# A change to a kernel

A Trainium2 kernel in raw Bass. Each change is traced through the code before it is run; then its result is given, and at the end why.

## The inputs

From the reference program:

~~~python
D_MODEL = 1024
BATCH = 1
SEQ = 1024
DEPTH = 1
HEAD_DIM = 64
N_Q_HEADS = D_MODEL // HEAD_DIM
N_KV_HEADS = 2
GQA_GROUP = N_Q_HEADS // N_KV_HEADS
WINDOW = 128
ATTN_WIDTH = N_Q_HEADS * HEAD_DIM
KV_WIDTH = N_KV_HEADS * HEAD_DIM
N_BUCKETS = 32
MAX_DISTANCE = 128
SGU_WIDTH = D_MODEL
SGU_GROUPS = 8
SGU_GROUP_DIM = SGU_WIDTH // SGU_GROUPS
CHUNK = 128
N_BRANCHES = 2
EPS = 1e-6
NEG_INF = -1e30
SPLITS = (ATTN_WIDTH, KV_WIDTH, KV_WIDTH, ATTN_WIDTH, SGU_WIDTH, SGU_WIDTH, SGU_WIDTH, D_MODEL, D_MODEL)
IN_COLS = 2 * ATTN_WIDTH + 2 * KV_WIDTH + 3 * SGU_WIDTH + N_BRANCHES * D_MODEL
kernel_name = "hybrid_swa_sink_gmlp_gated_block"
_drawn_inputs = setup_inputs
def setup_inputs(seed: int = 0) -> dict:
    key = jax.random.key(seed)
    ks = jax.random.split(key, 16)
    f32 = jnp.float32
    nrm = lambda k, shape, s: jax.random.normal(k, shape, f32) * s
    return {
        "x": nrm(ks[0], (BATCH, SEQ, D_MODEL), 1.0),
        "rel_bias": nrm(ks[1], (N_BUCKETS, N_Q_HEADS), 0.5),
        "pre_norm": 1.0 + nrm(ks[2], (DEPTH, D_MODEL), 0.05),
        "post_norm": 1.0 + nrm(ks[3], (DEPTH, D_MODEL), 0.05),
        "w_in": nrm(ks[4], (DEPTH, D_MODEL, IN_COLS), D_MODEL ** -0.5),
        "sinks": nrm(ks[5], (DEPTH, N_Q_HEADS), 0.5),
        "sgu_ln_g": 1.0 + nrm(ks[6], (DEPTH, SGU_WIDTH), 0.05),
        "sgu_ln_b": nrm(ks[7], (DEPTH, SGU_WIDTH), 0.02),
        "w_spatial": nrm(ks[8], (DEPTH, SGU_GROUPS, CHUNK, CHUNK), CHUNK ** -0.5),
        "b_spatial": 1.0 + nrm(ks[9], (DEPTH, SGU_GROUPS, CHUNK), 0.1),
        "w_branch_a": nrm(ks[10], (DEPTH, ATTN_WIDTH, D_MODEL), ATTN_WIDTH ** -0.5),
        "w_branch_b": nrm(ks[11], (DEPTH, SGU_WIDTH, D_MODEL), SGU_WIDTH ** -0.5),
        "w_out": nrm(ks[12], (DEPTH, D_MODEL, D_MODEL), D_MODEL ** -0.5),
    }
def setup_inputs(seed=0):
    import zlib
    import numpy as np
    out = dict(_drawn_inputs(seed))
    spreads = {}
    factors = {'sinks': 8.0, 'sgu_ln_g': 2.929, 'sgu_ln_b': 7.314}
    for name, (base, spread) in spreads.items():
        noise = np.random.default_rng([zlib.crc32(name.encode()), seed]).standard_normal(out[name].shape)
        drawn = base * np.exp(spread * noise) if base else spread * noise
        out[name] = __import__('jax').numpy.asarray(drawn.astype(out[name].dtype))
    for name, factor in factors.items():
        out[name] = (out[name] * factor).astype(out[name].dtype)
    return out
~~~

## The kernel

This version passes the check below. Parts that the changes do not touch are left out, as marked.

~~~python
import numpy as np
import concourse.bass as bass
from concourse import mybir
from contextlib import ExitStack
P = 128
D_MODEL = 1024
SEQ = 1024
HEAD_DIM = 64
N_HEADS = D_MODEL // HEAD_DIM
N_KV = 2
KT = D_MODEL // P
NT = SEQ // P
HALF = 512
N_BUCKETS = 32
MAX_DISTANCE = 128
WINDOW = 128
EPS = 1e-6
NEG_INF = -1e30
PAIRS = N_HEADS // 2
PAIRS_PER_KV = PAIRS // N_KV
Q_COL = 0
K_COL = Q_COL + D_MODEL
V_COL = K_COL + N_KV * HEAD_DIM
GA_COL = V_COL + N_KV * HEAD_DIM
U_COL = GA_COL + D_MODEL
VB_COL = U_COL + D_MODEL
GB_COL = VB_COL + D_MODEL
MGA_COL = GB_COL + D_MODEL
MGB_COL = MGA_COL + D_MODEL
N_U = NT
N_MB = N_U + 2 * KT
N_KVU = N_MB + 2 * KT
N_ATT = N_KVU + 2
N_YA = N_ATT + 3 * PAIRS
N_OUT = N_YA + KT
BIAS_ROW = 3 * P
def bucket_runs():
    dist = np.arange(WINDOW)
    exact = N_BUCKETS // 2
    large = exact + (np.log(np.maximum(dist, exact) / exact)
                     / np.log(MAX_DISTANCE / exact) * (N_BUCKETS - exact)).astype(np.int32)
    bucket = np.where(dist < exact, dist, np.minimum(large, N_BUCKETS - 1))
    return [(int(b), int(np.argmax(bucket == b)), int(np.sum(bucket <= b))) for b in np.unique(bucket)]
class Chain:
    def __init__(self, eng, sem):
        self.eng, self.sem, self.base, self.k = eng, sem, 0, 0
    def link(self, ins):
        self.k += 1
        ins.then_inc(self.sem, 1)
        self.eng.wait_ge(self.sem, self.base + self.k)
    def at(self, base):
        self.base, self.k = base, 0
def build(nc, x, rel_bias, pre_norm, post_norm, w_in, sinks, sgu_ln_g, sgu_ln_b,
# ... lines 54 to 57 left out
    ACT = mybir.ActivationFunctionType
    ALU = mybir.AluOpType
# ... lines 60 to 63 left out
    mix_d = nc.dram_tensor("mix_d", [KT, P, SEQ], f32)
    acc_d = nc.dram_tensor("acc_d", [KT, P, SEQ], f32)
    sig_d = nc.dram_tensor("sig_d", [KT, P, SEQ], f32)
    bias_d = nc.dram_tensor("bias_d", [N_HEADS, BIAS_ROW], f32)
    skew_d = nc.dram_tensor("skew_d", [N_HEADS, P, BIAS_ROW], f32)
    with ExitStack() as ctx:
        def sb(name, shape, dt=f32, scope=ctx):
            return scope.enter_context(nc.sbuf_tensor(name, shape, dt))
        def sem(name):
            return ctx.enter_context(nc.semaphore(name))
# ... lines 74 to 80 left out
        buf_t = sb("buf_t", [P, SEQ])
        buf_a = sb("buf_a", [P, SEQ])
        buf_b = sb("buf_b", [P, SEQ])
# ... lines 84 to 120 left out
            pt_hi = sb("pt_hi", [P, 512], f32r, s1)
# ... lines 122 to 129 left out
        acc = [ctx.enter_context(nc.psum_tensor(f"acc{b}", [P, 1024], f32)) for b in range(2)]
        ps_t = ctx.enter_context(nc.psum_tensor("ps_t", [P, 1024], f32))
        ps_m = ctx.enter_context(nc.psum_tensor("ps_m", [P, 1024], f32))
        ps_s, ps_p = ps_t[:, 0:512], ps_t[:, 512:1024]
        raw_in = [sem(f"raw_in{b}") for b in range(2)]
        hi_done, lo_done = sem("hi_done"), sem("lo_done")
        unit_done = sem("unit_done")
        acc_free = [sem(f"acc_free{b}") for b in range(2)]
# ... lines 138 to 153 left out
        ghi_ok, g_ready = sem("ghi_ok"), sem("g_ready")
        mtan_ok, acc_ok, spill_out = sem("mtan_ok"), sem("acc_ok"), sem("spill_out")
# ... lines 156 to 158 left out
        q_hi_ok, q_ok = sem("q_hi_ok"), sem("q_ok")
        scores_ok, scores_used, max_ok, exp_ok, inv_ok, prob_ok = (
            sem("scores_ok"), sem("scores_used"), sem("max_ok"), sem("exp_ok"), sem("inv_ok"), sem("prob_ok"))
        pt_done, pth_ok, ptl_ok, pv_done = sem("pt_done"), sem("pth_ok"), sem("ptl_ok"), sem("pv_done")
        otmp_ok, oadd_ok, gtan_ok, gate_ok, og_ok = (
            sem("otmp_ok"), sem("oadd_ok"), sem("gtan_ok"), sem("gate_ok"), sem("og_ok"))
# ... lines 165 to 172 left out
        def stand_alone(eng):
            eng.sem_inc(waited, 1)
        def tile(buf, i, n=SEQ):
            return buf[:, bass.ds(i * n, n)]
        def col3(buf, i):
            return buf[:, :].rearrange("p (k s) -> p k s", k=KT)[:, :, bass.ds(i * P, P)]
        def k3(buf):
            return buf[:, :].rearrange("p (k s) -> p k s", k=KT)
        land = (raw[0], raw[1], buf_t, buf_a)
        def half(c, i=0, s=0):
            return c // 2 + (s // 2) * i if s else c // 2
        @block.sync
        def _(sp):
            def load_raw(n, b, src, col):
                sp.wait_ge(hi_done, n - 1)
                stand_alone(sp)
                sp.wait_ge(lo_done, n - 1)
                stand_alone(sp)
                sp.dma_start(raw[b][:, :].rearrange("p (k c) -> p k c", c=P),
                             src[:, :, bass.ds(col, P)]).then_inc(raw_in[b], 16)
            def load_x(t, b):
                sp.dma_start(x_b[b][:, :], x[0, bass.ds(t * P, P), :]).then_inc(x_in[b], 16)
            def load_vb(k):
                if k >= 4:
                    sp.wait_ge(hi_done, k - 3)
                    sp.wait_ge(lo_done, k - 3)
                sp.dma_start(land[k % 4][:, :], w_in_t[:, k, VB_COL:VB_COL + D_MODEL]).then_inc(vb_in[k % 4], 16)
            def copy_h(t, b):
                sp.wait_ge(hs_lo, t + 1)
                stand_alone(sp)
                for src, dst in ((w_hi[b], ht_hi), (w_lo[b], ht_lo)):
                    sp.dma_start(col3(dst, t).bitcast(f32), k3(src).bitcast(f32)).then_inc(ht_in[b], 16)
# ... lines 205 to 220 left out
            def spill_mix(t, b):
                sp.wait_ge(mix_ok, t + 1)
                stand_alone(sp)
                sp.dma_start(mix_d[:, :, bass.ds(t * P, P)].rearrange("g p s -> p g s"),
                             mix_b[b][:, :].rearrange("p (g s) -> p g s", g=KT)).then_inc(mix_out[b], 16)
            def next_x(t, b):
                sp.wait_ge(tr_done, t)
                load_x(t, b)
                copy_h(t - 2, b)
# ... lines 230 to 244 left out
            def load_mix(g):
                sp.dma_start(buf_b[:, :], mix_d[bass.ds(g, 1), :, :].rearrange("a p s -> p (a s)")).then_inc(mix_in, 16)
# ... lines 247 to 268 left out
            def load_pair(p, i, r, last):
                    n = N_ATT + 3 * r + 6 * i
                    load_raw(n + 1, 1 - r, w_in_t, GA_COL + p * P)
                    load_raw(n + 2, r, w_in_t, MGA_COL + p * P)
                    sp.wait_ge(scores_used, 8 * p + 1)
                    sp.dma_start(bias_t[:, :].rearrange("p (h j) -> p h j", h=2),
                                 bass.AP(skew_d, p * (2 * P * BIAS_ROW) + (P - 1),
                                         [[BIAS_ROW - 1, P], [P * BIAS_ROW, 2], [1, 2 * P]])).then_inc(bias_in, 16)
                    if not last:
                        load_raw(n + 3, 1 - r, w_in_t, Q_COL + (p + 1) * P)
# ... lines 279 to 294 left out
            def load_res(t, b):
                sp.dma_start(x_r[b][:, :], x[0, bass.ds(t * P, P), :]).then_inc(xr_in[b], 16)
            def store(t, b):
                sp.wait_ge(y_ok, t + 1)
                sp.dma_start(out[0, bass.ds(t * P, P), :], (buf_a, buf_b)[b][:, :]).then_inc(y_out[b], 16)
# ... lines 300 to 310 left out
        def _(pe):
            def products(b, lh, ll, rh, rl):
                ops = []
                for k in range(KT):
                    for l, r, kind in ((lh, rh, 0), (lh, rl, 1), (ll, rh, 2)):
                        for hf in range(2):
                            ops.append((acc[b][:, hf * HALF:(hf + 1) * HALF], l[:, k * P:(k + 1) * P],
                                        r[:, k * SEQ + hf * HALF:k * SEQ + (hf + 1) * HALF],
                                        k == 0 and kind == 0, k == KT - 1 and kind == 2))
                return ops
            def run(ops):
                last = None
                for o, l, r, a, z in ops:
                    last = nc.tensor.matmul(o, l, r, start=a, stop=z, skip_group_check=True)
                return last
            def start_unit(n, hn, b):
                pe.wait_ge(lo_done, n + 1)
                pe.wait_ge(acc_free[b], hn)
            def unit(n, hn, b, rh, rl):
                start_unit(n, hn, b)
                run(products(b, w_hi[b], w_lo[b], rh, rl)).then_inc(unit_done, 1)
            def transpose_h(t, b):
                pe.wait_ge(h_ok, t + 1)
                for k in range(KT):
                    last = nc.tensor.transpose(ps_t[:, k * P:(k + 1) * P], x_b[b][:, k * P:(k + 1) * P], ident[:, :])
                last.then_inc(tr_done, 1)
            def mix(t):
                pe.wait_ge(vnl_ok, t + 1)
                for g in range(KT):
                    c = slice(g * P, (g + 1) * P)
                    nc.tensor.matmul(ps_m[:, c], vn_hi[:, c], ws_hi[:, c], start=True, stop=False, skip_group_check=True)
                    nc.tensor.matmul(ps_m[:, c], vn_hi[:, c], ws_lo[:, c], start=False, stop=False, skip_group_check=True)
                    last = nc.tensor.matmul(ps_m[:, c], vn_lo[:, c], ws_hi[:, c], start=False, stop=True, skip_group_check=True)
                last.then_inc(mix_done, 1)
            def vb_unit(t, b, more=True):
                pe.wait_ge(hs_lo, t + 1)
                ops = products(b, w_hi[b], w_lo[b], g_hi, g_lo)
                if more:
                    run(ops[:20])
                    transpose_h(t + 1, 1 - b)
                    ops = ops[20:]
                run(ops).then_inc(unit_done, 1)
# ... lines 353 to 395 left out
            def pair(kv, p, i, c, r, final=False):
                q_rows = half(c, i, 6) + 1
                def scores(blk):
                    s = 8 * p + blk
                    if blk == 0:
                        pe.wait_ge(acc_free[r], q_rows)
                    pe.wait_ge(scores_used, s + 1)
                    lo = P if blk == 0 else 0
                    kc = kv * SEQ + (blk - 1) * P
                    for h in range(2):
                        for kbuf, a in ((k_hi, True), (k_lo, False)):
                            last = nc.tensor.matmul(ps_s[:, h * 256 + lo:(h + 1) * 256], q_st[h][:, blk * P:(blk + 1) * P],
                                                    kbuf[:, kc + lo:kc + 256], start=a, stop=not a, skip_group_check=True)
                    last.then_inc(scores_ok, 1)
                def transpose_p(blk):
                    s = 8 * p + blk
                    pe.wait_ge(prob_ok, s + 1)
                    if blk > 0:
                        pe.wait_ge(ptl_ok, s)
                    for h in range(2):
                        for kb in ((1,) if blk == 0 else (0, 1)):
                            c0 = (2 * h + kb) * P
                            last = nc.tensor.transpose(ps_p[:, c0:c0 + P], prob[blk % 3][:, c0:c0 + P], ident[:, :])
                    last.then_inc(pt_done, 1)
                def values(blk):
                    s = 8 * p + blk
                    pe.wait_ge(ptl_ok, s + 1)
                    if blk in (4, 6):
                        pe.wait_ge(oadd_ok, 4 * p + blk // 2 - 1)
                    heads = lambda t, c0: t.rearrange("p (h c) -> p h c", h=2)[:, :, c0:c0 + P]
                    o = heads(ps_m[:, (blk // 2 % 2) * 512:(blk // 2 % 2 + 1) * 512], (blk % 2) * P)
                    kbs = (1,) if blk == 0 else (0, 1)
                    for kb in kbs:
                        v0 = (kv * NT + blk - 1 + kb) * P
                        for pt in (pt_hi, pt_lo):
                            last = nc.tensor.matmul(o, v_st[:, v0:v0 + P], heads(pt[:, :], kb * P),
                                                    start=(kb == kbs[0] and pt is pt_hi),
                                                    stop=(kb == 1 and pt is pt_lo), skip_group_check=True)
                    if blk % 2:
                        last.then_inc(pv_done, 1)
                n0 = c + 6 * i
                def start_ya(j):
                    start_unit(N_YA + j, half(N_YA), j)
                    if j == 0:
                        pe.wait_ge(g_ready, 2 * KT - 1)
                ops_a = products(1 - r, w_hi[1 - r], w_lo[1 - r], ht_hi, ht_lo)
                ops_m = products(r, w_hi[r], w_lo[r], ht_hi, ht_lo)
                beside = [(lambda: start_unit(n0 + 1, half(c + 1, i, 6), 1 - r), ops_a, True),
                          (lambda: start_unit(n0 + 2, half(c + 2, i, 6), r), ops_m, True)]
                if final:
                    ya = [products(j, w_hi[j], w_lo[j], g_hi, g_lo) for j in range(2)]
                    beside += [(lambda: start_ya(0), ya[0][:-6], False), (lambda: start_ya(1), ya[1][:-6], False)]
                    at = [12 + 10 * k for k in range(11)]
                else:
                    beside.append((lambda: start_unit(n0 + 3, half(c + 3, i, 6), 1 - r), ops_a, True))
                    at = [16 + 12 * k for k in range(11)]
                m = 0
                for start, ops, ends in beside:
                    start()
                    for n, op in enumerate(ops):
                        if m in at:
                            k = at.index(m)
                            if k < 8:
                                scores(k)
                            if 3 <= k:
                                values(k - 3)
                            if 2 <= k < 10:
                                transpose_p(k - 2)
                        last = run([op])
                        m += 1
                    if ends:
                        last.then_inc(unit_done, 1)
                if final:
                    pe.wait_ge(g_ready, 2 * KT)
                    for j in range(2):
                        run(ya[j][-6:]).then_inc(unit_done, 1)
            pe.wait_ge(klo_ok, 1)
            with pe.Fori(0, PAIRS_PER_KV // 2) as i:
# ... lines 474 to 496 left out
            def out_start(t, i, b):
                pe.wait_ge(mt_hi, t + 2)
                pe.wait_ge(mt_lo, t + 2)
                pe.wait_ge(acc_free[b], half(N_OUT, i, 2))
            pe.wait_ge(mt_hi, 1)
            pe.wait_ge(mt_lo, 1)
            pe.wait_ge(acc_free[0], half(N_OUT))
            out_half(0, 0, 0, True)
            out_start(1, 0, 1)
            out_half(1, 1, 0)
            out_half(0, 0, 1, True).then_inc(unit_done, 1)
            out_half(1, 1, 1).then_inc(unit_done, 1)
            with pe.Fori(1, NT // 2) as i:
                for b in range(2):
# ... lines 511 to 514 left out
        def _(act):
            def split_hi(n, hn, b, dst=None):
                act.wait_ge(raw_in[b], 16 * (hn + 1 - N_U // 2))
                act.wait_ge(unit_done, n - 1)
                nc.scalar.activation(w_hi[b][:, :] if dst is None else dst, raw[b][:, :], ACT.Copy).then_inc(hi_done, 1)
            def vb_hi(k):
                act.wait_ge(vb_in[k % 4], 16 * (k // 4 + 1))
                nc.scalar.activation(tile(g_hi, k), land[k % 4][:, :], ACT.Copy).then_inc(hi_done, 1)
            def square_x(t, ht, b):
                act.wait_ge(x_in[b], 16 * (ht + 1))
                nc.scalar.activation(junk[:, :], x_b[b][:, :], ACT.Square, accum_out=ssq[:, b:b + 1]).then_inc(ssq_ok, 1)
            def h_hi(t, n_tr, b):
                act.wait_ge(tr_done, n_tr)
                nc.scalar.activation(w_hi[b][:, :], ps_t[:, :], ACT.Copy).then_inc(hs_hi, 1)
            def gelu_v(t, b):
                act.wait_ge(unit_done, t + 1)
                nc.scalar.activation(buf_a[:, :], acc[b][:, :], ACT.Gelu).then_inc(acc_free[b], 1)
            def vn_split(t):
                act.wait_ge(vn_ok, t + 1)
                nc.scalar.activation(vn_hi[:, :], buf_a[:, :], ACT.Copy).then_inc(vnh_ok, 1)
# ... lines 535 to 571 left out
            with act.Fori(0, KT) as g:
                n = N_U + 2 * g
                act.wait_ge(unit_done, n + 1)
                nc.scalar.activation(buf_a[:, :], acc[0][:, :], ACT.Gelu).then_inc(acc_free[0], 1)
                split_hi(n + 2, half(N_U + 2, g, 2), 0)
                act.wait_ge(unit_done, n + 2)
                act.wait_ge(um_ok, g + 1)
                nc.scalar.activation(buf_t[:, :], acc[1][:, :], ACT.Tanh, scale=0.5).then_inc(gate_t_ok, 1)
                split_hi(n + 3, half(N_U + 3, g, 2), 1)
                act.wait_ge(prod_ok, g + 1)
                nc.scalar.activation(tile(g_hi, g), buf_t[:, :], ACT.Copy).then_inc(ghi_ok, 1)
            act.wait_ge(g_ready, KT)
            with act.Fori(0, KT) as j:
                n = N_MB + 2 * j
                act.wait_ge(unit_done, n + 1)
                act.wait_ge(acc_free[1], half(N_MB, j, 2))
                nc.scalar.activation(buf_t[:, :], acc[0][:, :], ACT.Tanh, scale=0.5).then_inc(acc_free[0], 1)
                split_hi(n + 2, half(N_MB + 2, j, 2), 0)
                split_hi(n + 3, half(N_MB + 3, j, 2), 1)
                act.wait_ge(acc_free[1], half(N_MB + 2, j, 2))
                act.dma_start(acc_d[bass.ds(j, 1), :, :].rearrange("a p s -> p (a s)"), buf_a[:, :]).then_inc(spill_out, 16)
            act.wait_ge(unit_done, N_KVU + 1)
            act.wait_ge(spill_out, 16 * (1 + KT))
            nc.scalar.activation(buf_a[:, :], acc[0][:, :], ACT.Copy).then_inc(acc_free[0], 1)
            split_hi(N_ATT, half(N_ATT), 0)
            act.wait_ge(acc_free[0], half(N_KVU) + 1)
            for kv in range(N_KV):
                rows = slice(kv * HEAD_DIM, (kv + 1) * HEAD_DIM)
                for hf in range(2):
                    last = nc.scalar.activation(k_hi[hf * HEAD_DIM:(hf + 1) * HEAD_DIM, kv * SEQ:(kv + 1) * SEQ],
                                                buf_a[rows, :], ACT.Copy)
            last.then_inc(khi_ok, 1)
            act.wait_ge(unit_done, N_KVU + 2)
            nc.scalar.activation(buf_b[:, :], acc[1][:, :], ACT.Copy).then_inc(acc_free[1], 1)
            split_hi(N_ATT + 1, half(N_ATT + 1), 1)
            def q_split(p, n0, hn, r):
                act.wait_ge(unit_done, n0 + 1)
                nc.scalar.activation(q_st[0][0:64, :], acc[r][0:64, :], ACT.Copy)
                nc.scalar.activation(q_st[1][64:128, :], acc[r][64:128, :], ACT.Copy).then_inc(q_hi_ok, 1)
                split_hi(n0 + 2, hn, r)
            q_split(0, N_ATT, half(N_ATT + 2), 0)
            act.wait_ge(vt_done, 1)
            for kv in range(N_KV):
                last = nc.scalar.activation(
                    v_st[:, :].rearrange("p (v t x d) -> p v t x d", v=N_KV, t=NT, x=2)[:, kv, :, 0, :],
                    ps_m[:, :].rearrange("p (t v d) -> p t v d", t=NT, v=N_KV)[:, :, kv, :], ACT.Copy)
            last.then_inc(vhi_ok, 1)
            def pair(p, i, c, r, final=False):
                n0 = c + 6 * i
                for k in range(12):
                    if k < 8:
                        s = 8 * p + k
                        lo = P if k == 0 else 0
                        act.wait_ge(max_ok, s + 1)
                        for h in range(2):
                            w = prob[k % 3][:, h * 256 + lo:(h + 1) * 256]
                            nc.scalar.activation(w, w, ACT.Exp, bias=neg_max[:, 2 * k + h:2 * k + h + 1],
                                                 accum_out=row_sum[:, 2 * k + h:2 * k + h + 1])
                        nc.scalar.activation(sink_e[:, 2 * k:2 * k + 2], sink_d[:, 2 * k:2 * k + 2], ACT.Exp).then_inc(exp_ok, 1)
                    if 2 <= k < 10:
                        s = 8 * p + k - 2
                        act.wait_ge(pt_done, s + 1)
                        if k == 2:
                            last = nc.scalar.activation(pt_hi[:, :].rearrange("p (h c) -> p h c", h=2)[:, :, P:256],
                                                        ps_p.rearrange("p (h c) -> p h c", h=2)[:, :, P:256], ACT.Copy)
                        else:
                            last = nc.scalar.activation(pt_hi[:, :], ps_p, ACT.Copy)
                        last.then_inc(pth_ok, 1)
                    if k >= 5 and k % 2:
                        g = (k - 5) // 2
                        gg = 4 * p + g
                        act.wait_ge(pv_done, gg + 1)
                        if g >= 2:
                            act.wait_ge(oadd_ok, gg - 1)
                        o = ps_m[:, (g % 2) * 512:(g % 2 + 1) * 512]
                        nc.scalar.activation(o_tmp[g % 2][0:64, :], o[64:128, 0:256], ACT.Copy)
                        nc.scalar.activation(o_tmp[g % 2][64:128, :], o[0:64, 256:512], ACT.Copy).then_inc(otmp_ok, 1)
                    if k == 2:
                        act.wait_ge(unit_done, n0 + 2)
                        act.wait_ge(spill_out, 16 * (1 + KT) + 16 * p)
                        nc.scalar.activation(buf_t[:, :], acc[1 - r][:, :], ACT.Tanh, scale=0.5).then_inc(gtan_ok, 1)
                        split_hi(n0 + 3, half(c + 3, i, 6), 1 - r)
                    if k == (8 if final else 6):
                        act.wait_ge(unit_done, n0 + 3)
                        act.wait_ge(acc_free[1 - r], half(c + 1, i, 6) + 1)
                        nc.scalar.activation(buf_t[:, :], acc[r][:, :], ACT.Tanh, scale=0.5).then_inc(acc_free[r], 1)
                        split_hi(n0 + 4, half(c + 4, i, 6), r)
                if not final:
                    q_split(p + 1, n0 + 3, half(c + 5, i, 6), 1 - r)
                act.wait_ge(og_ok, p + 1)
                nc.scalar.activation(tile(g_hi, p), buf_b[:, :], ACT.Copy).then_inc(ghi_ok, 1)
                act.wait_ge(siga_ok, p + 1)
                act.dma_start(sig_d[bass.ds(p, 1), :, :].rearrange("a p s -> p (a s)"), buf_t[:, :]).then_inc(spill_out, 16)
            with act.Fori(0, PAIRS // 2 - 1) as i:
                for r in range(2):
# ... lines 667 to 669 left out
            def load_merge(j):
                act.dma_start(buf_t[:, :], sig_d[bass.ds(j, 1), :, :].rearrange("a p s -> p (a s)")).then_inc(sigr_in, 16)
                act.dma_start(buf_a[:, :], acc_d[bass.ds(j, 1), :, :].rearrange("a p s -> p (a s)")).then_inc(accr_in, 16)
            def merged_hi(j):
                act.wait_ge(mrg_ok, j + 1)
                nc.scalar.activation(tile(ht_hi, j), buf_b[:, :], ACT.Copy).then_inc(mhi_ok, 1)
            act.wait_ge(spill_out, 16 * (1 + KT + PAIRS))
            act.wait_ge(g_ready, 2 * KT)
            load_merge(0)
            with act.Fori(0, KT // 2 - 1) as i:
                for b in range(2):
                    j = 2 * i + b
                    split_hi(N_YA + b + 2 + 2 * i, half(N_YA + 2, i, 2), b)
                    merged_hi(j)
                    act.wait_ge(g_ready, 2 * KT + j + 1)
                    load_merge(j + 1)
            def split_out(s):
                r = N_OUT + s
                act.wait_ge(raw_in[r % 2], 16 * (r // 2 + 1 - N_U // 2))
                if s >= 4:
                    act.wait_ge(unit_done, N_OUT)
                nc.scalar.activation(tile(wo_hi if s < 4 else g_hi, s % 4), raw[r % 2][:, :], ACT.Copy).then_inc(hi_done, 1)
            def tile_hi(t, b, k0=0, k1=KT):
                act.wait_ge(unit_done, N_OUT + t - 1)
                nc.scalar.activation(w_hi[b][:, k0 * P:k1 * P].rearrange("p (k s) -> p k s", k=k1 - k0),
                                     ht_hi[:, :].bitcast(f32).rearrange("p (k s) -> p k s", k=KT)[:, k0:k1, bass.ds(t * P, P)],
                                     ACT.Copy).then_inc(mt_hi, 1)
            split_out(0)
            split_out(1)
            merged_hi(KT - 2)
            act.wait_ge(g_ready, 3 * KT - 1)
            load_merge(KT - 1)
            split_out(2)
# ... lines 703 to 706 left out
            def square_out(t, b):
                if isinstance(t, int):
                    act.wait_ge(osq_ok, t)
                else:
                    act.wait_ge(mt_hi, t + 3)
                act.wait_ge(unit_done, N_OUT + t + 1)
                nc.scalar.activation(junk[:, :], acc[b][:, :], ACT.Square, accum_out=ssq[:, b:b + 1]).then_inc(osq_ok, 1)
# ... lines 714 to 725 left out
        def _(pool):
            def split_lo(n, b):
                pool.wait_ge(hi_done, n + 1)
                nc.gpsimd.tensor_tensor(w_lo[b][:, :], raw[b][:, :], w_hi[b][:, :].bitcast(f32), ALU.subtract).then_inc(lo_done, 1)
            def split_lo_to(n, b, dst, hi):
                pool.wait_ge(hi_done, n + 1)
                nc.gpsimd.tensor_tensor(dst, raw[b][:, :], hi.bitcast(f32), ALU.subtract).then_inc(lo_done, 1)
            def rsqrt_h(t, b):
                pool.wait_ge(msq_ok, t + 1)
                nc.gpsimd.tensor_tensor(rstd[:, b:b + 1], msq[:, b:b + 1], neg_half[:, :], ALU.pow).then_inc(rstd_ok, 1)
            def rsqrt_ln(t):
                pool.wait_ge(var_ok, t + 1)
                nc.gpsimd.tensor_tensor(ln_rstd[:, :], var_eps[:, :], neg_half[:, :], ALU.pow).then_inc(lnr_ok, 1)
            def vn_low(t):
                pool.wait_ge(vnh_ok, t + 1)
                nc.gpsimd.tensor_tensor(vn_lo[:, :], buf_a[:, :], vn_hi[:, :].bitcast(f32), ALU.subtract).then_inc(vnl_ok, 1)
# ... lines 742 to 778 left out
            def pair(p, i, c, r, final=False):
                n0 = c + 6 * i
                for k in range(8):
                    s = 8 * p + k
                    lo = P if k == 0 else 0
                    pool.wait_ge(inv_ok, s + 1)
                    stand_alone(pool)
                    for h in range(2):
                        w = prob[k % 3][:, h * 256 + lo:(h + 1) * 256]
                        last = nc.gpsimd.tensor_scalar(w, w, inv_den[:, 2 * k + h:2 * k + h + 1], 0.5, ALU.mult, ALU.mult)
                    last.then_inc(prob_ok, 1)
                    if k == 2:
                        split_lo(n0 + 3, 1 - r)
                    if k == (7 if final else 6):
                        pool.wait_ge(acc_free[r], half(c + 2, i, 6) + 1)
                        stand_alone(pool)
                        nc.gpsimd.tensor_scalar(buf_t[:, :], buf_t[:, :], 0.5, 0.5, ALU.mult, ALU.add).then_inc(siga_ok, 1)
                        split_lo(n0 + 4, r)
                pool.wait_ge(oadd_ok, 4 * p + 4)
                nc.gpsimd.tensor_tensor(buf_b[:, :], buf_b[:, :], buf_a[:, :], ALU.mult).then_inc(og_ok, 1)
                pool.wait_ge(ghi_ok, KT + p + 1)
                nc.gpsimd.tensor_tensor(tile(g_lo, p), buf_b[:, :], tile(g_hi, p).bitcast(f32), ALU.subtract).then_inc(g_ready, 1)
                if not final:
                    split_lo(n0 + 5, 1 - r)
# ... lines 803 to 810 left out
            def split_out(s):
                r = N_OUT + s
                if s < 4:
                    split_lo_to(r, r % 2, tile(wo_lo, s), tile(wo_hi, s))
                else:
                    split_lo_to(r, r % 2, tile(g_hi, s), tile(g_hi, s - 4))
            for s in range(4):
                split_out(s)
            def rsqrt_out(t, b):
                pool.wait_ge(oms_ok, t + 1)
                nc.gpsimd.tensor_tensor(rstd[:, b:b + 1], msq[:, b:b + 1], neg_half[:, :], ALU.pow).then_inc(ors_ok, 1)
# ... lines 822 to 827 left out
        def _(dve):
            own = Chain(dve, dve_own)
            def mean_sq(t, b):
                dve.wait_ge(ssq_ok, t + 1)
                nc.vector.tensor_scalar(msq[:, b:b + 1], ssq[:, b:b + 1], 1.0 / D_MODEL, EPS, ALU.mult, ALU.add).then_inc(msq_ok, 1)
            def norm_h(t, b):
                dve.wait_ge(rstd_ok, t + 1)
                nc.vector.scalar_tensor_tensor(out=x_b[b][:, :], in0=x_b[b][:, :], scalar=rstd[:, b:b + 1],
                                               in1=pre_b[:, :], op0=ALU.mult, op1=ALU.mult).then_inc(h_ok, 1)
            def h_lo(t, b):
                dve.wait_ge(hs_hi, t + 1)
                nc.vector.tensor_tensor(w_lo[b][:, :], ps_t[:, :], w_hi[b][:, :].bitcast(f32), ALU.subtract).then_inc(hs_lo, 1)
            def mix_read(t, ht, b):
                dve.wait_ge(mix_done, t + 1)
                dve.wait_ge(mix_out[b], 16 * (ht + 1))
                nc.vector.tensor_tensor(mix_b[b][:, :], ps_m[:, :], bs_b[:, :], ALU.add).then_inc(mix_ok, 1)
# ... lines 844 to 856 left out
            LN_LINKS = 4
            def vb_lo(k):
                dve.wait_ge(hi_done, k + 1)
                nc.vector.tensor_tensor(tile(g_lo, k), land[k % 4][:, :], tile(g_hi, k).bitcast(f32), ALU.subtract).then_inc(lo_done, 1)
# ... lines 861 to 891 left out
            with dve.Fori(0, KT) as g:
                dve.wait_ge(acc_free[0], half(N_U + 2, g, 2))
                dve.wait_ge(mix_in, 16 * (g + 1))
                nc.vector.tensor_tensor(buf_a[:, :], buf_a[:, :], buf_b[:, :], ALU.mult).then_inc(um_ok, 1)
                dve.wait_ge(gate_t_ok, g + 1)
                nc.vector.scalar_tensor_tensor(out=buf_t[:, :], in0=buf_t[:, :], scalar=1.0, in1=acc[1][:, :],
                                               op0=ALU.add, op1=ALU.mult).then_inc(acc_free[1], 1)
                dve.wait_ge(um_ok, g + 1)
                dve.wait_ge(acc_free[1], half(N_U + 2, g, 2))
                nc.vector.scalar_tensor_tensor(out=buf_t[:, :], in0=buf_t[:, :], scalar=0.5, in1=buf_a[:, :],
                                               op0=ALU.mult, op1=ALU.mult).then_inc(prod_ok, 1)
                dve.wait_ge(prod_ok, g + 1)
                dve.wait_ge(ghi_ok, g + 1)
                nc.vector.tensor_tensor(tile(g_lo, g), buf_t[:, :], tile(g_hi, g).bitcast(f32), ALU.subtract).then_inc(g_ready, 1)
            base = own.base + own.k
            with dve.Fori(0, KT) as j:
                own.at(base + j)
                dve.wait_ge(acc_free[0], half(N_MB + 2, j, 2))
                own.link(nc.vector.tensor_scalar(buf_t[:, :], buf_t[:, :], 0.5, 0.5, ALU.mult, ALU.add))
                dve.wait_ge(unit_done, N_MB + 2 + 2 * j)
                dve.wait_ge(spill_out, 16 * (j + 1))
                nc.vector.tensor_tensor(buf_a[:, :], acc[1][:, :], buf_t[:, :], ALU.mult).then_inc(acc_free[1], 1)
            base = base + KT
            dve.wait_ge(khi_ok, 1)
# ... lines 916 to 923 left out
            v5 = v_st[:, :].rearrange("p (v t x d) -> p v t x d", v=N_KV, t=NT, x=2)
            v5f = v_st[:, :].bitcast(f32).rearrange("p (v t x d) -> p v t x d", v=N_KV, t=NT, x=2)
            for kv in range(N_KV):
                last = nc.vector.tensor_tensor(
                    v5[:, kv, :, 1, :], ps_m[:, :].rearrange("p (t v d) -> p t v d", t=NT, v=N_KV)[:, :, kv, :],
                    v5f[:, kv, :, 0, :], ALU.subtract)
            last.then_inc(scores_used, 1)
            dve.wait_ge(sink_in, 16)
            def q_lo(p, r):
                dve.wait_ge(q_hi_ok, p + 1)
                nc.vector.tensor_tensor(q_st[0][64:128, :], acc[r][0:64, :], q_st[0][0:64, :].bitcast(f32), ALU.subtract)
                nc.vector.tensor_tensor(q_st[1][0:64, :], acc[r][64:128, :], q_st[1][64:128, :].bitcast(f32),
                                        ALU.subtract).then_inc(acc_free[r], 1)
            q_lo(0, 0)
            def pair(p, i, c, r, final=False):
                own.link(nc.vector.tensor_copy(sink_p[:, :], sink_b[:, bass.ds(2 * p, 2)]))
                dve.wait_ge(bias_in, 16 * (p + 1))
                for k in range(12):
                    if k < 8:
                        lo = P if k == 0 else 0
                        c2 = slice(2 * k, 2 * k + 2)
                        dve.wait_ge(scores_ok, 8 * p + k + 1)
                        stand_alone(dve)
                        for h in range(2):
                            cs = slice(h * 256 + lo, (h + 1) * 256)
                            last = nc.vector.tensor_tensor_reduce(
                                out=prob[k % 3][:, cs], in0=ps_s[:, cs], in1=bias_t[:, cs], scale=HEAD_DIM ** -0.5,
                                scalar=sink_p[:, h:h + 1], op0=ALU.add, op1=ALU.max,
                                accum_out=row_max[:, 2 * k + h:2 * k + h + 1])
                        last.then_inc(scores_used, 1)
                        dve.wait_ge(scores_used, 8 * p + k + 2)
                        nc.vector.tensor_scalar(neg_max[:, c2], row_max[:, c2], -1.0, None, ALU.mult)
                        nc.vector.tensor_tensor(sink_d[:, c2], sink_p[:, :], row_max[:, c2],
                                                ALU.subtract).then_inc(max_ok, 1)
                    if 1 <= k < 9:
                        m2 = slice(2 * k - 2, 2 * k)
                        dve.wait_ge(exp_ok, 8 * p + k)
                        own.link(nc.vector.tensor_tensor(denom[:, m2], row_sum[:, m2], sink_e[:, m2], ALU.add))
                        nc.vector.reciprocal(inv_den[:, m2], denom[:, m2]).then_inc(inv_ok, 1)
                    if 2 <= k < 10:
                        dve.wait_ge(pth_ok, 8 * p + k - 1)
                        if k == 2:
                            v = lambda t: t.rearrange("p (h c) -> p h c", h=2)[:, :, P:256]
                            last = nc.vector.tensor_tensor(v(pt_lo[:, :]), v(ps_p), v(pt_hi[:, :].bitcast(f32)), ALU.subtract)
                        else:
                            last = nc.vector.tensor_tensor(pt_lo[:, :], ps_p, pt_hi[:, :].bitcast(f32), ALU.subtract)
                        last.then_inc(ptl_ok, 1)
                    if k >= 5 and k % 2:
                        g = (k - 5) // 2
                        if g == 0:
                            dve.wait_ge(g_ready, KT + p)
                        dve.wait_ge(otmp_ok, 4 * p + g + 1)
                        o = ps_m[:, (g % 2) * 512:(g % 2 + 1) * 512]
                        cols = slice(g * 256, (g + 1) * 256)
                        nc.vector.tensor_tensor(buf_b[0:64, cols], o[0:64, 0:256], o_tmp[g % 2][0:64, :], ALU.add)
                        nc.vector.tensor_tensor(buf_b[64:128, cols], o[64:128, 256:512], o_tmp[g % 2][64:128, :],
                                                ALU.add).then_inc(oadd_ok, 1)
                    if k == 2:
                        dve.wait_ge(g_ready, KT + p)
                        dve.wait_ge(gtan_ok, p + 1)
                        nc.vector.scalar_tensor_tensor(out=buf_a[:, :], in0=buf_t[:, :], scalar=1.0, in1=acc[1 - r][:, :],
                                                       op0=ALU.add, op1=ALU.mult).then_inc(acc_free[1 - r], 1)
                if not final:
                    q_lo(p + 1, 1 - r)
            with dve.Fori(0, PAIRS // 2 - 1) as i:
                own.at(base + 2 * (NT + 1) * i)
                for r in range(2):
# ... lines 991 to 994 left out
            def tile_lo(t, b, k0=0, k1=KT):
                dve.wait_ge(unit_done, N_OUT + t - 1)
                nc.vector.tensor_copy(w_lo[b][:, k0 * P:k1 * P].rearrange("p (k s) -> p k s", k=k1 - k0),
                                      ht_lo[:, :].bitcast(f32).rearrange("p (k s) -> p k s", k=KT)[:, k0:k1, bass.ds(t * P, P)]
                                      ).then_inc(mt_lo, 1)
            def merge(j, i, b):
                    dve.wait_ge(unit_done, N_YA + 1 + b + 2 * i)
                    dve.wait_ge(sigr_in, 16 * (j + 1))
                    nc.vector.tensor_tensor(buf_b[:, :], acc[b][:, :], buf_t[:, :], ALU.mult).then_inc(acc_free[b], 1)
                    dve.wait_ge(acc_free[b], half(N_YA + 2, i, 2))
                    dve.wait_ge(accr_in, 16 * (j + 1))
                    nc.vector.tensor_tensor(buf_b[:, :], buf_b[:, :], buf_a[:, :], ALU.add).then_inc(mrg_ok, 1)
                    dve.wait_ge(mhi_ok, j + 1)
                    nc.vector.tensor_tensor(tile(ht_lo, j), buf_b[:, :], tile(ht_hi, j).bitcast(f32), ALU.subtract).then_inc(g_ready, 1)
            dve.wait_ge(g_ready, 2 * KT)
            with dve.Fori(0, KT // 2 - 1) as i:
                for b in range(2):
                    merge(2 * i + b, i, b)
            merge(KT - 2, KT // 2 - 1, 0)
            dve.wait_ge(g_ready, 3 * KT - 1)
            tile_lo(0, 0, 0, KT - 1)
            merge(KT - 1, KT // 2 - 1, 1)
            dve.wait_ge(g_ready, 3 * KT)
            tile_lo(0, 0, KT - 1, KT)
            tile_lo(1, 1)
            dve.wait_ge(post_in, 16)
            def out_tile(t, b, ht, first):
                y = (buf_a, buf_b)[b]
                dve.wait_ge(osq_ok, t + 1)
                nc.vector.tensor_scalar(msq[:, b:b + 1], ssq[:, b:b + 1], 1.0 / D_MODEL, EPS, ALU.mult, ALU.add).then_inc(oms_ok, 1)
                if not first:
                    dve.wait_ge(y_out[b], 16 * ht)
                dve.wait_ge(ors_ok, t + 1)
                nc.vector.scalar_tensor_tensor(out=y[:, :], in0=acc[b][:, :], scalar=rstd[:, b:b + 1], in1=buf_t[:, :],
                                               op0=ALU.mult, op1=ALU.mult).then_inc(acc_free[b], 1)
                dve.wait_ge(acc_free[b], N_OUT // 2 + 1 + ht)
                dve.wait_ge(xr_in[b], 16 * (ht + 1))
                nc.vector.tensor_tensor(y[:, :], y[:, :], x_r[b][:, :], ALU.add).then_inc(y_ok, 1)
# ... lines 1033 to 1042 left out
INPUTS = ("x", "rel_bias", "pre_norm", "post_norm", "w_in", "sinks", "sgu_ln_g", "sgu_ln_b", "w_spatial",
          "b_spatial", "w_branch_a", "w_branch_b", "w_out")
def kernel(**inputs):
# ... lines 1046 to 1049 left out
    for name in INPUTS:
        a = np.ascontiguousarray(inputs[name])
        arrays["in_" + name] = a
        args.append(nc.dram_tensor("in_" + name, a.shape, mybir.dt.from_np(a.dtype), kind="ExternalInput").ap())
    args.append(nc.dram_tensor("out", inputs["x"].shape, mybir.dt.float32, kind="ExternalOutput").ap())
# ... lines 1055 to 1058 left out
~~~

## The check

Each version is built for the chip and then run in the instruction-level simulator with its race detector on. The run must end, and the outputs must be finite and agree with the reference within bounds. A version can fail by a data race, a semaphore race, a deadlock, NaN or inf, wrong values, a read of memory that it has not written, or a refusal by the build. The simulator fills memory that was never written with NaN and refuses most reads of bytes that still belong to an earlier tile. The race detector takes semaphore waits and drains, with what follows from them, as order. Queue order serves between TensorE's matmuls and transposes, except in the row-tile case below; on another engine it does not order a compute instruction's write after an earlier compute instruction's read, whatever the distance. It also counts as data races, when nothing orders them, two engines on one PSUM bank and 32-partition quadrant, reads included; two matmuls from different row tiles of one tiling mode into one bank and quadrant; and two Pool instructions in which different Q7 cores both read or both write the same 16 partitions, the cores being counted from each operand's start partition. A wait on an engine's compute instruction covers its earlier compute instructions. Most reads of SBUF or PSUM bytes last written under another tensor's name are refused, padding included.

## Change 1, to the kernel above

~~~diff
--- before.py
+++ after.py
@@ -445,22 +445,21 @@
                 if final:
                     ya = [products(j, w_hi[j], w_lo[j], g_hi, g_lo) for j in range(2)]
                     beside += [(lambda: start_ya(0), ya[0][:-6], False), (lambda: start_ya(1), ya[1][:-6], False)]
-                    at = [12 + 10 * k for k in range(11)]
                 else:
                     beside.append((lambda: start_unit(n0 + 3, half(c + 3, i, 6), 1 - r), ops_a, True))
-                    at = [16 + 12 * k for k in range(11)]
+                at = [18 + 12 * k for k in range(11)]
                 m = 0
                 for start, ops, ends in beside:
                     start()
                     for n, op in enumerate(ops):
                         if m in at:
                             k = at.index(m)
-                            if k < 8:
-                                scores(k)
                             if 3 <= k:
                                 values(k - 3)
                             if 2 <= k < 10:
                                 transpose_p(k - 2)
+                            if k < 8:
+                                scores(k)
                         last = run([op])
                         m += 1
                     if ends:
@@ -606,7 +605,7 @@
             split_hi(N_ATT + 1, half(N_ATT + 1), 1)
             def q_split(p, n0, hn, r):
                 act.wait_ge(unit_done, n0 + 1)
-                nc.scalar.activation(q_st[0][0:64, :], acc[r][0:64, :], ACT.Copy)
+                nc.scalar.activation(q_st[0][0:64, :], acc[r][0:64, :], ACT.Copy).then_inc(q_hi_ok, 1)
                 nc.scalar.activation(q_st[1][64:128, :], acc[r][64:128, :], ACT.Copy).then_inc(q_hi_ok, 1)
                 split_hi(n0 + 2, hn, r)
             q_split(0, N_ATT, half(N_ATT + 2), 0)
@@ -619,6 +618,32 @@
             def pair(p, i, c, r, final=False):
                 n0 = c + 6 * i
                 for k in range(12):
+                    if k >= 5 and k % 2:
+                        g = (k - 5) // 2
+                        gg = 4 * p + g
+                        act.wait_ge(pv_done, gg + 1)
+                        if g >= 2:
+                            act.wait_ge(oadd_ok, gg - 1)
+                        o = ps_m[:, (g % 2) * 512:(g % 2 + 1) * 512]
+                        nc.scalar.activation(o_tmp[g % 2][0:64, :], o[64:128, 0:256], ACT.Copy)
+                        nc.scalar.activation(o_tmp[g % 2][64:128, :], o[0:64, 256:512], ACT.Copy).then_inc(otmp_ok, 1)
+                    if k == 3:
+                        act.wait_ge(unit_done, n0 + 2)
+                        act.wait_ge(spill_out, 16 * (1 + KT) + 16 * p)
+                        nc.scalar.activation(buf_t[:, :], acc[1 - r][:, :], ACT.Tanh, scale=0.5).then_inc(gtan_ok, 1)
+                    if k == 7:
+                        act.wait_ge(unit_done, n0 + 3)
+                        act.wait_ge(acc_free[1 - r], half(c + 1, i, 6) + 1)
+                        nc.scalar.activation(buf_t[:, :], acc[r][:, :], ACT.Tanh, scale=0.5).then_inc(acc_free[r], 1)
+                    if 2 <= k < 10:
+                        s = 8 * p + k - 2
+                        act.wait_ge(pt_done, s + 1)
+                        if k == 2:
+                            last = nc.scalar.activation(pt_hi[:, :].rearrange("p (h c) -> p h c", h=2)[:, :, P:256],
+                                                        ps_p.rearrange("p (h c) -> p h c", h=2)[:, :, P:256], ACT.Copy)
+                        else:
+                            last = nc.scalar.activation(pt_hi[:, :], ps_p, ACT.Copy)
+                        last.then_inc(pth_ok, 1)
                     if k < 8:
                         s = 8 * p + k
                         lo = P if k == 0 else 0
@@ -628,33 +653,9 @@
                             nc.scalar.activation(w, w, ACT.Exp, bias=neg_max[:, 2 * k + h:2 * k + h + 1],
                                                  accum_out=row_sum[:, 2 * k + h:2 * k + h + 1])
                         nc.scalar.activation(sink_e[:, 2 * k:2 * k + 2], sink_d[:, 2 * k:2 * k + 2], ACT.Exp).then_inc(exp_ok, 1)
-                    if 2 <= k < 10:
-                        s = 8 * p + k - 2
-                        act.wait_ge(pt_done, s + 1)
-                        if k == 2:
-                            last = nc.scalar.activation(pt_hi[:, :].rearrange("p (h c) -> p h c", h=2)[:, :, P:256],
-                                                        ps_p.rearrange("p (h c) -> p h c", h=2)[:, :, P:256], ACT.Copy)
-                        else:
-                            last = nc.scalar.activation(pt_hi[:, :], ps_p, ACT.Copy)
-                        last.then_inc(pth_ok, 1)
-                    if k >= 5 and k % 2:
-                        g = (k - 5) // 2
-                        gg = 4 * p + g
-                        act.wait_ge(pv_done, gg + 1)
-                        if g >= 2:
-                            act.wait_ge(oadd_ok, gg - 1)
-                        o = ps_m[:, (g % 2) * 512:(g % 2 + 1) * 512]
-                        nc.scalar.activation(o_tmp[g % 2][0:64, :], o[64:128, 0:256], ACT.Copy)
-                        nc.scalar.activation(o_tmp[g % 2][64:128, :], o[0:64, 256:512], ACT.Copy).then_inc(otmp_ok, 1)
-                    if k == 2:
-                        act.wait_ge(unit_done, n0 + 2)
-                        act.wait_ge(spill_out, 16 * (1 + KT) + 16 * p)
-                        nc.scalar.activation(buf_t[:, :], acc[1 - r][:, :], ACT.Tanh, scale=0.5).then_inc(gtan_ok, 1)
+                    if k == 3:
                         split_hi(n0 + 3, half(c + 3, i, 6), 1 - r)
-                    if k == (8 if final else 6):
-                        act.wait_ge(unit_done, n0 + 3)
-                        act.wait_ge(acc_free[1 - r], half(c + 1, i, 6) + 1)
-                        nc.scalar.activation(buf_t[:, :], acc[r][:, :], ACT.Tanh, scale=0.5).then_inc(acc_free[r], 1)
+                    if k == 7:
                         split_hi(n0 + 4, half(c + 4, i, 6), r)
                 if not final:
                     q_split(p + 1, n0 + 3, half(c + 5, i, 6), 1 - r)
@@ -787,9 +788,9 @@
                         w = prob[k % 3][:, h * 256 + lo:(h + 1) * 256]
                         last = nc.gpsimd.tensor_scalar(w, w, inv_den[:, 2 * k + h:2 * k + h + 1], 0.5, ALU.mult, ALU.mult)
                     last.then_inc(prob_ok, 1)
-                    if k == 2:
+                    if k == 3:
                         split_lo(n0 + 3, 1 - r)
-                    if k == (7 if final else 6):
+                    if k == 7:
                         pool.wait_ge(acc_free[r], half(c + 2, i, 6) + 1)
                         stand_alone(pool)
                         nc.gpsimd.tensor_scalar(buf_t[:, :], buf_t[:, :], 0.5, 0.5, ALU.mult, ALU.add).then_inc(siga_ok, 1)
@@ -930,8 +931,9 @@
             last.then_inc(scores_used, 1)
             dve.wait_ge(sink_in, 16)
             def q_lo(p, r):
-                dve.wait_ge(q_hi_ok, p + 1)
+                dve.wait_ge(q_hi_ok, 2 * p + 1)
                 nc.vector.tensor_tensor(q_st[0][64:128, :], acc[r][0:64, :], q_st[0][0:64, :].bitcast(f32), ALU.subtract)
+                dve.wait_ge(q_hi_ok, 2 * p + 2)
                 nc.vector.tensor_tensor(q_st[1][0:64, :], acc[r][64:128, :], q_st[1][64:128, :].bitcast(f32),
                                         ALU.subtract).then_inc(acc_free[r], 1)
             q_lo(0, 0)
@@ -939,6 +941,16 @@
                 own.link(nc.vector.tensor_copy(sink_p[:, :], sink_b[:, bass.ds(2 * p, 2)]))
                 dve.wait_ge(bias_in, 16 * (p + 1))
                 for k in range(12):
+                    if k >= 5 and k % 2:
+                        g = (k - 5) // 2
+                        if g == 0:
+                            dve.wait_ge(g_ready, KT + p)
+                        dve.wait_ge(otmp_ok, 4 * p + g + 1)
+                        o = ps_m[:, (g % 2) * 512:(g % 2 + 1) * 512]
+                        cols = slice(g * 256, (g + 1) * 256)
+                        nc.vector.tensor_tensor(buf_b[0:64, cols], o[0:64, 0:256], o_tmp[g % 2][0:64, :], ALU.add)
+                        nc.vector.tensor_tensor(buf_b[64:128, cols], o[64:128, 256:512], o_tmp[g % 2][64:128, :],
+                                                ALU.add).then_inc(oadd_ok, 1)
                     if k < 8:
                         lo = P if k == 0 else 0
                         c2 = slice(2 * k, 2 * k + 2)
@@ -968,17 +980,7 @@
                         else:
                             last = nc.vector.tensor_tensor(pt_lo[:, :], ps_p, pt_hi[:, :].bitcast(f32), ALU.subtract)
                         last.then_inc(ptl_ok, 1)
-                    if k >= 5 and k % 2:
-                        g = (k - 5) // 2
-                        if g == 0:
-                            dve.wait_ge(g_ready, KT + p)
-                        dve.wait_ge(otmp_ok, 4 * p + g + 1)
-                        o = ps_m[:, (g % 2) * 512:(g % 2 + 1) * 512]
-                        cols = slice(g * 256, (g + 1) * 256)
-                        nc.vector.tensor_tensor(buf_b[0:64, cols], o[0:64, 0:256], o_tmp[g % 2][0:64, :], ALU.add)
-                        nc.vector.tensor_tensor(buf_b[64:128, cols], o[64:128, 256:512], o_tmp[g % 2][64:128, :],
-                                                ALU.add).then_inc(oadd_ok, 1)
-                    if k == 2:
+                    if k == 3:
                         dve.wait_ge(g_ready, KT + p)
                         dve.wait_ge(gtan_ok, p + 1)
                         nc.vector.scalar_tensor_tensor(out=buf_a[:, :], in0=buf_t[:, :], scalar=1.0, in1=acc[1 - r][:, :],
~~~

### Trace

1. Hunks in order.
   - PE `pair`: `at` becomes 18+12k in both cases. The slot order becomes `values(k-3)`, `transpose_p(k-2)`, `scores(k)`. It touches `ps_s`, `ps_p`, `ps_m`.
   - ACT `q_split`: a second increment of `q_hi_ok`.
   - ACT `pair`: the `o_tmp` copies, both Tanh reads and the `pt_hi` copy move ahead of Exp. The first Tanh and its split move to k=3, the second to k=7 (it was 6, or 8 in the final pair).
   - Pool: `split_lo(n0+3)` at k=3, the sigmoid scaling and `split_lo(n0+4)` at k=7.
   - DVE `q_lo`: waits 2p+1 and 2p+2.
   - DVE `pair`: the `buf_b` add goes first, the `buf_a` product at k=3.

2. Slot positions. `products` gives 8·3·2 = 48 ops. Slots fall at m = 18, 30, 42 (k=0..2, unit n0+1), 54, 66, 78, 90 (k=3..6, unit n0+2), and 102, 114, 126, 138 (k=7..10). A non-final pair has 144 ops, so all eleven slots run. The final pair has 48+48+42+42 = 180, and slot 10 (m=138) is the first op of `ya[1]`, after `start_ya(1)`.

3. PE slot k against DVE. Can the new order lock?
   - `values(k-3)` needs `ptl_ok` 8p+k-2, from DVE iteration k-1.
   - `transpose_p(k-2)` needs `prob_ok` for block k-2: Pool k-2, from `inv_ok` in DVE iteration k-1, from Exp k-2 in ACT iteration k-2.
   - `scores(k)` needs the reduce of k-1, in DVE iteration k-1.
   - DVE iteration k-1 needs scores k-1 and `pth_ok` for block k-3, whose transpose is in slot k-1.

   Every need points at an earlier slot or iteration, so there is no cycle.

4. ACT iteration k now waits `pt_done` for block k-2 before `max_ok` of k. PE does that transpose before `scores(k)`, and it depends only on iteration k-1 work. The early `o_tmp` at k=5 waits `pv_done` 4p+1, raised by `values(1)` in slot 4; at k=11 it waits `values(7)`, slot 10. DVE's early add at iteration k waits `otmp_ok` from the start of ACT iteration k. `values(4)` in slot 7 waits `oadd_ok` 4p+1 from DVE k=5; `values(6)` in slot 9 waits 4p+2 from k=7. The order is acyclic.

5. First Tanh at k=3. `unit_done` n0+2 rises after m=47, between slots 2 and 3, so ACT iteration 3 does not need slot 3 for it. `split_hi(n0+3)` follows Exp 3, whose scores come in slot 3 (m=54). Unit n0+2 starts at m=48 and waits `lo_done` n0+3, which the previous pair's `split_lo(n0+5, 1 - r)` (its n0+5 is this n0+2) supplied. At m=96 `start_unit(n0+3, …)` needs `lo_done` n0+4 (Pool k=3, from `hi_done` n0+4 at ACT k=3) and the `acc_free[1-r]` that DVE raises at k=3. Slots 3 to 6 need nothing later than Pool k=4 and DVE k=5. Pool's k=3 wait is met by ACT k=3, which does not need Pool 3. Closed.

6. Second Tanh at k=7. `unit_done` n0+3 rises after m=95, before slot 7. It overwrites `buf_t`, which DVE's product reads: `act.wait_ge(acc_free[1 - r], half(c + 1, i, 6) + 1)` covers that read. The first Tanh keeps `spill_out, 16 * (1 + KT) + 16 * p`, covering the previous pair's spill. Pool scales `buf_t` after `acc_free[r]`, raised by that Tanh; ACT's spill waits `siga_ok`. The `buf_a` product still waits `g_ready` KT+p, after Pool's earlier read. Ordered.

7. Final pair: p=7, r=1, n0=63, N_YA=66. `start_ya(0)` needs `lo_done` 67 (Pool k=3), `acc_free[0]` (DVE k=3) and `g_ready` 15 (pair 6). `start_ya(1)` at m=138 now stands before slot 10. Could that lock? It needs `lo_done` 68 from Pool k=7, which needs `prob` 7 (Exp 7 at ACT 7, denominator at DVE 8) and ACT's k=7 split. That split waits `unit_done` 66, which rises after m=95. DVE 8 needs only slot 8's transpose. `acc_free[1]` must reach 33; the units 1, 3, …, 65 are 33, the last freed by the k=7 Tanh. None of this needs slot 10. The load of `raw[1]` for unit 67 is in left-out lines, partly; `load_raw` as printed waits only for counts 66, that is `hi_done` and `lo_done` through unit 65. Its place in SP's list is unseen, and the old code needed it before ACT iteration 9.

8. `q_lo` split. ACT copies `acc[r][64:128]` while DVE may already read `acc[r][0:64]`: same two banks, but quadrants 2, 3 against 0, 1. The Trainium skill's PSUM page states that accesses in different quadrants of one bank do not collide. DVE's second read waits 2p+2, so ACT's second copy is complete. DVE writes `q_st[0][64:128]`, ACT then writes `q_st[1][64:128]`: different tensors. PE's earlier reads of `q_st` precede `unit_done` n0+1, which ACT awaited before the first increment. Counts: two per pair, p=0 gives 1, 2, p=7 gives 15, 16. Both increments come from ACT, whose queue the skill's PSUM page calls strict FIFO, so 2p+1 means the first copy. No other printed wait uses `q_hi_ok`.

9. Buffer reuse. `prob[k%3]`: the reduce of k overwrites block k-3, transposed in slot k-1; `scores_ok` of k follows that. `pt_hi`: `values(blk-1)` still precedes `transpose_p(blk)`, so `pt_done` covers its reads; `pt_lo` follows through `pth_ok`. `ps_p`: `transpose_p` waits `ptl_ok` for the previous block. `ps_s` and `ps_p` are separate banks, so a reduce beside a transpose does not meet it.

10. `ps_m`: groups alternate banks. ACT's copy of g=2 waits `oadd_ok` 4p+1, so DVE has left bank 0 and `o_tmp[0]`. `values(4)` and `values(6)` carry the same protection, odd blocks follow on PE. The next pair's `values(0)` waits `ptl_ok` 8(p+1)+1, after DVE's k=11 add. `buf_b` at g=0 keeps its `g_ready` wait. The `own` chain still has 1+8 = 9 links per pair.

11. Weights: `split_hi(n0+3)` overwrites `w_hi[1-r]` after `unit_done` n0+2, and `split_lo` follows through `hi_done`. `split_hi(n0+4)` likewise waits n0+3. No operand is new in shape or engine, and nothing unwritten is read.

12. Weighing: no fault found. The riskiest new access is DVE's read of `acc[r][0:64]` beside ACT's copy of `acc[r][64:128]`; the disjoint quadrants and `dve.wait_ge(q_hi_ok, 2 * p + 2)` close it. The residual risk is the unseen load of unit 67 before `start_ya(1)`. The forecast is a pass.

Verdict before the run: it passes the check (chance of passing: 87 in 100).

### Result

The version passed the check.

## Why change 1 passed

A near version failed with a data race:

~~~text
RaceCondition: Single-core race (core 0)
WRITE(pt_hi) without proper synchronization with prior op READ(pt_hi) which is PE instruction #2413, but this WRITE is only synchronized with PE instructions through #2408.
Prior Instruction I-1528 :  PE Matmult wait:S[ptl_ok]>=R[PE_tmp_1450] out=[dt.float32@ps_m_set:[[1024, 128], [256, 2], [1, 128]]] in=[dt.float32r@pt_hi_set+128:[[512, 128], [256, 2], [1, 128]], dt.float32r@v_st_set:[[2048, 128], [1, 128]]] start_tensor_calc=True stop_tensor_calc=False tile_size=(128, 128) tile_position=(0, 0) 
[cut]
~~~

From that version to this one:

~~~diff
--- before.py
+++ after.py
@@ -455,10 +455,10 @@
                         if m in at:
                             k = at.index(m)
+                            if 3 <= k:
+                                values(k - 3)
                             if 2 <= k < 10:
                                 transpose_p(k - 2)
                             if k < 8:
                                 scores(k)
-                            if 3 <= k:
-                                values(k - 3)
                         last = run([op])
                         m += 1
~~~

The place most easily broken is the reuse of `pt_hi`. ACT rewrites it after `act.wait_ge(pt_done, s + 1)`, and that is the only wait in that block, so the increment must come after the matmuls that read the previous block's `pt_hi`. In this version a slot issues `values(k - 3)` first, then `transpose_p(k - 2)`, whose last transpose does `last.then_inc(pt_done, 1)`. In slot 4, `values(1)` reads `pt_hi` and then `transpose_p(2)` raises `pt_done`. A wait on an engine's compute instruction covers its earlier compute instructions (the check's text), so ACT's write is ordered after the reads.

The near version has `values(k - 3)` last, after `transpose_p` and `scores`. `pt_done` then rises before the `values` matmuls of that slot. The message says this: the `pt_hi` write is synchronised with PE only through #2408, while the reading matmul is #2413. That the wait reaching #2408 is the one on `pt_done` is likely; the message does not name it. The passing kernel before the change also issued `values` ahead of `transpose_p`. On a chip the overwrite could corrupt the attention product; not run.

The trace in hindsight. The forecast was right. Step 9 decided it: `values(blk-1)` precedes `transpose_p(blk)`, "so `pt_done` covers its reads". Step 7's remark on the old code holds: the old `split_hi(n0 + 4, …)` stood under `k == (8 if final else 6)`, so in the final pair that load was needed in iteration 8, before iteration 9. The slots, `acc_free[1]` at 33 and the 9 links recount correctly. Step 7 left a doubt on SP's partly left-out lines, the load of unit 67 before `start_ya(1)`; the pass settles it for the simulator.

To carry over. When blocks within a slot are reordered and a consumer waits on only one increment, check that every read of the buffer it will overwrite is still issued before the instruction carrying that increment.
